# First full version of the layer in direct Bass: pool and short-conv mixer, PEER routing and expert gather, synchronised by hand across five engines

A Trainium2 kernel in raw Bass, reviewed for correctness before it was run.

## The reference

~~~python
import math, functools
import jax, jax.numpy as jnp
from jax import lax
import numpy as np
D_MODEL = 1024
BATCH = 1
SEQ = 1024
DEPTH = 1
N_META = 16
MIX_WIDTH = D_MODEL
MIX_A = MIX_WIDTH // 2
MIX_B = MIX_WIDTH - MIX_A
N_POOL_GROUPS = 4
POOL_GROUP_DIM = MIX_A // N_POOL_GROUPS
POOL_WINDOWS = (2, 4, 8, 16)
N_CONV_HEADS = 8
CONV_WIDTH = 3
MIX_IN = MIX_A + 3 * MIX_B
N_PEER_HEADS = 8
N_KEYS = 128
N_EXPERTS = N_KEYS * N_KEYS
D_QUERY = 256
D_QUERY_HALF = D_QUERY // 2
PEER_TOPK = 16
TOKEN_BLOCK = 128
EPS = 1e-6
kernel_name = "hymba_pool_shortconv_peer_layer"
def rmsnorm(x, g):
    xf = x.astype(jnp.float32)
    y = xf * lax.rsqrt(jnp.mean(xf * xf, axis=-1, keepdims=True) + EPS)
    return (y * g.astype(jnp.float32)).astype(x.dtype)
def causal_pool_minus_self(u, window):
    L = u.shape[1]
    uf = u.astype(jnp.float32)
    c = jnp.cumsum(uf, axis=1)
    c_shift = jnp.pad(c, ((0, 0), (window, 0), (0, 0)))[:, :L]
    count = jnp.minimum(jnp.arange(1, L + 1), window).astype(jnp.float32)
    mean = (c - c_shift) / count[None, :, None]
    return (mean - uf).astype(u.dtype)
def pool_mixer(a, pool_w, pool_scale):
    B, L, _ = a.shape
    groups = a.reshape(B, L, N_POOL_GROUPS, POOL_GROUP_DIM)
    pooled = jnp.stack([causal_pool_minus_self(groups[:, :, g], POOL_WINDOWS[g])
                        for g in range(N_POOL_GROUPS)], axis=2)
    y = jnp.einsum('blgc,gcd->blgd', pooled, pool_w)
    return y.reshape(B, L, MIX_A) * pool_scale
def short_conv_mixer(b_gate, c_gate, val, conv_w):
    u = c_gate * val
    L = u.shape[1]
    up = jnp.pad(u, ((0, 0), (CONV_WIDTH - 1, 0), (0, 0)))
    conv = up[:, 0:L] * conv_w[0]
    for k in range(1, CONV_WIDTH):
        conv = conv + up[:, k:k + L] * conv_w[k]
    return b_gate * conv
def peer_retrieve(xn, w_query, sub_keys):
    T = xn.shape[0]
    q = (xn @ w_query).reshape(T, N_PEER_HEADS, 2, D_QUERY_HALF)
    s = jnp.einsum('thpc,hpkc->thpk', q.astype(jnp.float32), sub_keys.astype(jnp.float32))
    s1, i1 = lax.top_k(s[:, :, 0], PEER_TOPK)
    s2, i2 = lax.top_k(s[:, :, 1], PEER_TOPK)
    cand_s = (s1[..., :, None] + s2[..., None, :]).reshape(T, N_PEER_HEADS, PEER_TOPK * PEER_TOPK)
    cand_i = (i1[..., :, None] * N_KEYS + i2[..., None, :]).reshape(T, N_PEER_HEADS, PEER_TOPK * PEER_TOPK)
    top_s, pos = lax.top_k(cand_s, PEER_TOPK)
    idx = jnp.take_along_axis(cand_i, pos, axis=-1)
    gates = jax.nn.softmax(top_s, axis=-1)
    return idx, gates
def peer_experts(xn, idx, gates, expert_u, expert_v):
    T, D = xn.shape
    HK = N_PEER_HEADS * PEER_TOPK
    pad = (-T) % TOKEN_BLOCK
    xb = jnp.pad(xn, ((0, pad), (0, 0))).reshape(-1, TOKEN_BLOCK, D)
    ib = jnp.pad(idx.reshape(T, HK), ((0, pad), (0, 0))).reshape(-1, TOKEN_BLOCK, HK)
    gb = jnp.pad(gates.reshape(T, HK), ((0, pad), (0, 0))).reshape(-1, TOKEN_BLOCK, HK)
    def block(args):
        xblk, iblk, gblk = args
        u = expert_u[iblk]
        v = expert_v[iblk]
        act = jax.nn.gelu(jnp.einsum('tkd,td->tk', u, xblk).astype(jnp.float32), approximate=False)
        return jnp.einsum('tk,tkd->td', (gblk * act).astype(v.dtype), v)
    out = lax.map(block, (xb, ib, gb))
    return out.reshape(-1, D)[:T].astype(xn.dtype)
def setup_inputs(seed: int = 0) -> dict:
    key = jax.random.key(seed)
    ks = jax.random.split(key, 16)
    f32 = jnp.float32
    nrm = lambda k, shape, scale: jax.random.normal(k, shape, f32) * scale
    gain = lambda k, shape: 1.0 + 0.02 * jax.random.normal(k, shape, f32)
    return {
        "x": jax.random.normal(ks[0], (BATCH, SEQ, D_MODEL), f32),
        "meta_tokens": nrm(ks[1], (N_META, D_MODEL), 1.0),
        "norm_mix_g": gain(ks[2], (DEPTH, D_MODEL)),
        "w_in": nrm(ks[3], (DEPTH, D_MODEL, MIX_IN), D_MODEL ** -0.5),
        "pool_w": nrm(ks[4], (DEPTH, N_POOL_GROUPS, POOL_GROUP_DIM, POOL_GROUP_DIM), POOL_GROUP_DIM ** -0.5),
        "pool_scale": 1.0 + 0.1 * jax.random.normal(ks[5], (DEPTH, MIX_A), f32),
        "conv_w": nrm(ks[6], (DEPTH, CONV_WIDTH, MIX_B), CONV_WIDTH ** -0.5),
        "norm_a_g": gain(ks[7], (DEPTH, MIX_A)),
        "norm_b_g": gain(ks[8], (DEPTH, MIX_B)),
        "w_out": nrm(ks[9], (DEPTH, MIX_WIDTH, D_MODEL), MIX_WIDTH ** -0.5),
        "norm_ffn_g": gain(ks[10], (DEPTH, D_MODEL)),
        "w_query": nrm(ks[11], (DEPTH, D_MODEL, N_PEER_HEADS * D_QUERY), D_MODEL ** -0.5),
        "sub_keys": nrm(ks[12], (DEPTH, N_PEER_HEADS, 2, N_KEYS, D_QUERY_HALF), D_QUERY_HALF ** -0.5),
        "expert_u": nrm(ks[13], (DEPTH, N_EXPERTS, D_MODEL), D_MODEL ** -0.5),
        "expert_v": nrm(ks[14], (DEPTH, N_EXPERTS, D_MODEL), 0.5),
        "norm_final_g": gain(ks[15], (D_MODEL,)),
    }
def reference(x, meta_tokens, norm_mix_g, w_in, pool_w, pool_scale, conv_w, norm_a_g, norm_b_g,
              w_out, norm_ffn_g, w_query, sub_keys, expert_u, expert_v, norm_final_g):
    B = x.shape[0]
    meta = jnp.broadcast_to(meta_tokens.astype(x.dtype)[None], (B, N_META, D_MODEL))
    h = jnp.concatenate([meta, x], axis=1)
    for layer in range(DEPTH):
        xn = rmsnorm(h, norm_mix_g[layer])
        proj = xn @ w_in[layer]
        a = proj[..., :MIX_A]
        b_gate = proj[..., MIX_A:MIX_A + MIX_B]
        c_gate = proj[..., MIX_A + MIX_B:MIX_A + 2 * MIX_B]
        val = proj[..., MIX_A + 2 * MIX_B:]
        ya = rmsnorm(pool_mixer(a, pool_w[layer], pool_scale[layer]), norm_a_g[layer])
        yb = rmsnorm(short_conv_mixer(b_gate, c_gate, val, conv_w[layer]), norm_b_g[layer])
        h = h + jnp.concatenate([ya, yb], axis=-1) @ w_out[layer]
        if layer == DEPTH - 1:
            h = h[:, N_META:]
        Bh, Lh, _ = h.shape
        xf = rmsnorm(h, norm_ffn_g[layer]).reshape(Bh * Lh, D_MODEL)
        idx, gates = peer_retrieve(xf, w_query[layer], sub_keys[layer])
        h = h + peer_experts(xf, idx, gates, expert_u[layer], expert_v[layer]).reshape(Bh, Lh, D_MODEL)
    return rmsnorm(h, norm_final_g)
_drawn_inputs = setup_inputs
def setup_inputs(seed=0):
    import zlib
    import numpy as np
    out = dict(_drawn_inputs(seed))
    spreads = {}
    factors = {'meta_tokens': 2.734,
     'norm_a_g': 30.076,
     'norm_b_g': 31.472,
     'norm_final_g': 23.553,
     'norm_ffn_g': 16.868}
    for name, (base, spread) in spreads.items():
        noise = np.random.default_rng([zlib.crc32(name.encode()), seed]).standard_normal(out[name].shape)
        drawn = base * np.exp(spread * noise) if base else spread * noise
        out[name] = __import__('jax').numpy.asarray(drawn.astype(out[name].dtype))
    for name, factor in factors.items():
        out[name] = (out[name] * factor).astype(out[name].dtype)
    return out
~~~

## The kernel

A first version; none has passed the check yet.

The kernel runs the whole layer on one core. It takes the sequence in two halves of 512 tokens (plus 16 lead-in columns) through norm, projection, pooling, short convolution, output projection, query and key scores, with four PSUM bank pairs rotating between TensorE and the engines that empty them. Residual rows, normalised rows and scores are parked in DRAM. A second loop then ranks keys per 128-token tile and gathers expert rows through a 16-slot ring, overlapping the ranking of the next tile with the expert arithmetic of the current one. Counting semaphores, some primed at the start, carry the ordering between engines.

~~~python
import concourse.bass as bass
from concourse import mybir
from concourse.alu_op_type import AluOpType as ALU
from contextlib import ExitStack
FP32 = mybir.dt.float32
U32 = mybir.dt.uint32
ACT = mybir.ActivationFunctionType
AX = mybir.AxisListType
P = 128
D = 1024
KD = D // P
SEQ, META = 1024, 16
HALVES = 2
HT = SEQ // HALVES
TT = HT // P
TILES = SEQ // P
COLS = HT + META
HB = COLS // 2
CT = 16
NG = 4
HEADS, KEYS, TOPK = 8, 128, 16
HP = 2 * HEADS
HK = HEADS * TOPK
SLOTW = 512
EPS = 1e-6
LOWEST = -3.0e38
RING = 16
CREDIT = RING
def program(nc, hT, x, w_in, w_out, w_query, sub_keys, pool_w, small, rows_g, expert_u, expert_v, out):
    h2_d = nc.dram_tensor("h2_scratch", (TILES, P, D), FP32, kind="Internal").ap()
    xf_d = nc.dram_tensor("xf_scratch", (TILES, P, D), FP32, kind="Internal").ap()
    s_d = nc.dram_tensor("score_scratch", (TILES, P, HP * KEYS), FP32, kind="Internal").ap()
    steps = ([("sumsq", 0, "act")] + [("proj", c, "act") for c in range(CT)]
             + [("pool", i, "act") for i in range(2)] + [("ynorm", 0, "act")]
             + [("outp", t, "dve") for t in range(TT)] + [("turn", t, "act") for t in range(TT)]
             + [("query", c, "act") for c in range(CT // 2)] + [("score", i, "act") for i in range(2 * TT)])
    NSTEP = len(steps)
    PAIRS = 4
    assert NSTEP % PAIRS == 0
    position = {(kind, i): n for n, (kind, i, _) in enumerate(steps)}
    per_half = {e: sum(s[2] == e for s in steps) for e in ("act", "dve")}
    def emptied_until(n):
        e = steps[n][2]
        return e, sum(s[2] == e for s in steps[:n + 1])
    LOADS = 10
    ctx = ExitStack()
    with ctx:
        def sb(name, shape, dt=FP32):
            return ctx.enter_context(nc.sbuf_tensor(name, shape, dt))
        def sem(name):
            return ctx.enter_context(nc.semaphore(name))
        arena = sb("arena", [P, 2 * KD * SLOTW + KD * HT + KD * COLS])
        wslot = [arena[:, i * KD * SLOTW:(i + 1) * KD * SLOTW].rearrange("p (k n) -> p k n", k=KD) for i in range(2)]
        o = 2 * KD * SLOTW
        yT = arena[:, o:o + KD * HT].rearrange("p (k t) -> p k t", k=KD)
        o += KD * HT
        xnT = arena[:, o:o + KD * COLS].rearrange("p (k t) -> p k t", k=KD)
        ring = arena[:, 0:RING * D].rearrange("p (r d) -> p r d", r=RING)
        proj = sb("proj", [P, CT, COLS])
        tA = sb("tA", [P, COLS])
        tB = sb("tB", [P, COLS])
        std = sb("std", [P, 2 * HT])
        rstd = sb("rstd", [P, 2 * HT])
        xt = sb("xt", [P, 2, D])
        h2b = sb("h2b", [P, 2, D])
        xfb = sb("xfb", [P, 2, D])
        junk = sb("junk", [P, 2, D])
        scores = sb("scores", [P, HP * KEYS])
        work = sb("work", [P, 2 * KEYS * 2])
        onehot = sb("onehot", [P, TOPK * TOPK])
        col = sb("col", [P, 16])
        smalls = sb("smalls", [P, 32])
        skT = sb("skT", [P, HP * KEYS])
        poolw = sb("poolw", [P, NG, P])
        grow = sb("grow", [P, 2, D])
        ident = sb("ident", [P, P])
        ones = sb("ones", [P, P])
        iota = sb("iota", [P, TOPK])
        tops = sb("tops", [P, HP, TOPK])
        topi = sb("topi", [P, HP, TOPK], U32)
        best = sb("best", [P, HEADS, TOPK])
        pos = sb("pos", [P, HEADS, TOPK], U32)
        digit = sb("digit", [P, 2, TOPK], U32)
        half_i = sb("half_i", [P, 2, HK])
        gexp = sb("gexp", [P, HEADS, TOPK])
        gsum = sb("gsum", [P, 2, HEADS])
        idx = sb("idx", [P, HK], U32)
        gates = sb("gates", [P, HK])
        dots = sb("dots", [P, HK])
        gelu = sb("gelu", [P, HK])
        weight = sb("weight", [P, HK])
        acc = sb("acc", [P, 2, D])
        psum = ctx.enter_context(nc.psum_tensor("pairs", [P, PAIRS, 2 * HT], FP32))
        g_mix, pscale = smalls[:, 0:8], smalls[:, 8:12]
        convw = smalls[:, 12:24].rearrange("p (w c) -> p w c", w=3)
        g_ab = smalls[:, 24:32]
        eps = col[:, 0:1]
        const_in = sem("const_in")
        const_dve = sem("const_dve")
        const_pool = sem("const_pool")
        w_loaded = [sem(f"w_loaded{i}") for i in range(2)]
        w_used = sem("w_used")
        xT_loaded = sem("xT_loaded")
        xt_loaded = [sem(f"xt_loaded{i}") for i in range(2)]
        squares = sem("squares")
        pe_step = sem("pe_step")
        act_emptied = sem("act_emptied")
        dve_emptied = sem("dve_emptied")
        emptied = {"act": act_emptied, "dve": dve_emptied}
        std_ready = sem("std_ready")
        xn_ready = sem("xn_ready")
        pooled = sem("pooled")
        conv_done = sem("conv_done")
        y_ready = sem("y_ready")
        xf_ready = sem("xf_ready")
        kept = [sem(f"kept{i}") for i in range(2)]
        scores_kept = sem("scores_kept")
        s_loaded = sem("s_loaded")
        s_used = sem("s_used")
        blk_loaded = sem("blk_loaded")
        blk_used = sem("blk_used")
        routed = sem("routed")
        shifted = sem("shifted")
        exped = sem("exped")
        row_in = [sem(f"row_in{i}") for i in range(RING)]
        rows_used = sem("rows_used")
        pool_go = sem("pool_go")
        gelu_done = sem("gelu_done")
        h3_ready = sem("h3_ready")
        root_done = sem("root_done")
        out_ready = sem("out_ready")
        out_kept = sem("out_kept")
        block = ctx.enter_context(nc.Block())
        @block.sync
        def _(sp):
            sp.dma_start(smalls[:], small).then_inc(const_in, 16)
            sp.dma_start(skT[:], sub_keys).then_inc(const_in, 16)
            sp.dma_start(poolw[:].rearrange("p g n -> p (g n)"), pool_w).then_inc(const_in, 16)
            sp.dma_start(grow[:].rearrange("p g n -> p (g n)"), rows_g).then_inc(const_in, 16)
            with sp.Fori(0, HALVES) as h:
                sp.wait_ge(pe_step, h * NSTEP + 1)
                sp.wait_ge(act_emptied, h * per_half["act"] + 1)
                sp.dma_start(xnT, hT[:, :, bass.ds(h * HT, COLS)]).then_inc(xT_loaded, 16)
                for n in range(LOADS):
                    sp.wait_ge(w_used, h * LOADS + n + 1)
                    src = w_in if n < 4 else w_out if n < 6 else w_query
                    c = (n if n < 4 else n - 4 if n < 6 else n - 6) * SLOTW
                    sp.dma_start(wslot[n % 2], src[:, :, c:c + SLOTW]).then_inc(w_loaded[n % 2], 16)
            with sp.Fori(0, TILES) as b:
                sp.wait_ge(s_used, b + 1)
                sp.wait_ge(scores_kept, 16 * TILES)
                sp.dma_start(scores[:], s_d[bass.ds(b, 1), :, :].rearrange("o p n -> (o p) n")).then_inc(s_loaded, 16)
                sp.wait_ge(blk_used, b + 1)
                sp.wait_ge(kept[0], 32 * TILES // 2)
                sp.wait_ge(kept[1], 32 * TILES // 2)
                sp.dma_start(xfb[:, 0, :], xf_d[bass.ds(b, 1), :, :].rearrange("o p n -> (o p) n")).then_inc(blk_loaded, 16)
                sp.dma_start(h2b[:, 0, :], h2_d[bass.ds(b, 1), :, :].rearrange("o p n -> (o p) n")).then_inc(blk_loaded, 16)
        @block.gpsimd
        def _(pool):
            pool.wait_ge(const_dve, 1)
            nc.gpsimd.affine_select(out=ident[:], in_=ident[:], compare_op=ALU.is_equal, fill=0.0, base=0,
                                    pattern=[[-1, P]], channel_multiplier=1).then_inc(const_pool, 1)
            nc.gpsimd.iota(iota[:], [[1, TOPK]], base=0, channel_multiplier=0,
                           allow_small_or_imprecise_dtypes=True).then_inc(const_pool, 1)
            with pool.Fori(0, HALVES) as h:
                for t in range(TT):
                    pool.wait_ge(xf_ready, h * TT + t + 1)
                    pool.sem_inc(pool_go, 1)
                    row = bass.ds(h * TT + t, 1)
                    pool.dma_start(h2_d[row, :, :].rearrange("o p n -> (o p) n"), h2b[:, t % 2, :]).then_inc(kept[t % 2], 16)
                    pool.dma_start(xf_d[row, :, :].rearrange("o p n -> (o p) n"), xfb[:, t % 2, :]).then_inc(kept[t % 2], 16)
                for t in range(TT):
                    _, until = emptied_until(position["score", 2 * t + 1])
                    pool.wait_ge(act_emptied, (h + 1) * per_half["act"] + until)
                    pool.sem_inc(pool_go, 1)
                    pool.dma_start(s_d[bass.ds(h * TT + t, 1), :, :].rearrange("o p n -> (o p) n"), scores[:]).then_inc(scores_kept, 16)
            with pool.Fori(0, TILES) as b:
                pool.wait_ge(routed, b + 1)
                pool.sem_inc(pool_go, 1)
                for n in range(2 * HK):
                    pool.wait_ge(rows_used, b * (2 * HK) + n + 1)
                    pool.sem_inc(pool_go, 1)
                    k = n % HK
                    nc.gpsimd.indirect_dma_start(
                        out=ring[:, n % RING, :], out_offset=None, in_=expert_u if n < HK else expert_v,
                        in_offset=bass.IndirectOffsetOnAxis(ap=idx[:, k:k + 1], axis=0)).then_inc(row_in[n % RING], 16)
        @block.tensor
        def _(pe):
            pe.sem_inc(w_used, 2)
            pe.sem_inc(pe_step, 1)
            pe.wait_ge(const_in, 64)
            pe.wait_ge(const_dve, 2)
            pe.wait_ge(const_pool, 2)
            with pe.Fori(0, HALVES) as h:
                def pair_free(n):
                    e, until = emptied_until((n - PAIRS) % NSTEP)
                    pe.wait_ge(emptied[e], (h + (n >= PAIRS)) * per_half[e] + until)
                load = [0]
                def next_slot():
                    n = load[0]
                    load[0] += 1
                    pe.wait_ge(w_loaded[n % 2], h * (16 * LOADS // 2) + 16 * (n // 2 + 1))
                    return wslot[n % 2]
                for n, (kind, i, _) in enumerate(steps):
                    pair = psum[:, n % PAIRS, :]
                    pair_free(n)
                    if kind == "sumsq":
                        pe.wait_ge(squares, h * 2 + 1)
                        for c in range(2):
                            for k in range(KD):
                                last = nc.tensor.matmul(pair[:, c * HT:c * HT + HB], ones[:], proj[:, k, c * HB:(c + 1) * HB],
                                                        start=(k == 0), stop=(k == KD - 1))
                    elif kind == "proj":
                        if i % 4 == 0:
                            w = next_slot()
                        for c in range(2):
                            for k in range(KD):
                                if i == 0 and c == 0:
                                    pe.wait_ge(xn_ready, h * KD + k + 1)
                                last = nc.tensor.matmul(pair[:, c * HT:c * HT + HB], w[:, k, (i % 4) * P:(i % 4 + 1) * P],
                                                        xnT[:, k, c * HB:(c + 1) * HB], start=(k == 0), stop=(k == KD - 1))
                        if i % 4 == 3:
                            pe.drain()
                            pe.sem_inc(w_used, 1)
                    elif kind == "pool":
                        for c in range(2):
                            pe.wait_ge(pooled, h * NG + 2 * i + c + 1)
                            last = nc.tensor.matmul(pair[:, c * HT:(c + 1) * HT], poolw[:, 2 * i + c, :], yT[:, 2 * i + c, :],
                                                    start=True, stop=True)
                    elif kind == "ynorm":
                        pe.wait_ge(squares, h * 2 + 2)
                        for c in range(2):
                            for k in range(NG):
                                last = nc.tensor.matmul(pair[:, c * HT:(c + 1) * HT], ones[:], xnT[:, c * NG + k, 0:HT],
                                                        start=(k == 0), stop=(k == NG - 1))
                    elif kind == "outp":
                        if i == 0:
                            wo = [next_slot(), next_slot()]
                            pe.wait_ge(y_ready, h * KD + KD)
                        for c in range(2):
                            for k in range(KD):
                                last = nc.tensor.matmul(pair[:, c * HT:(c + 1) * HT], yT[:, k, i * P:(i + 1) * P], wo[c][:, k, :],
                                                        start=(k == 0), stop=(k == KD - 1))
                        if i == TT - 1:
                            pe.drain()
                            pe.sem_inc(w_used, 2)
                    elif kind == "turn":
                        pe.wait_ge(xf_ready, h * TT + i + 1)
                        for k in range(KD):
                            last = nc.tensor.transpose(pair[:, k * P:(k + 1) * P], xfb[:, i % 2, k * P:(k + 1) * P], ident[:])
                    elif kind == "query":
                        if i == 0:
                            e, until = emptied_until(position["turn", TT - 1])
                            pe.wait_ge(emptied[e], (h + 1) * per_half[e] + until)
                        if i % 2 == 0:
                            w = next_slot()
                        for c in range(2):
                            m = (2 * i + c) % 4
                            for k in range(KD):
                                last = nc.tensor.matmul(pair[:, c * HT:(c + 1) * HT], w[:, k, m * P:(m + 1) * P], xnT[:, k, 0:HT],
                                                        start=(k == 0), stop=(k == KD - 1))
                        if i % 2 == 1:
                            pe.drain()
                            pe.sem_inc(w_used, 1)
                    elif kind == "score":
                        if i == 0:
                            e, until = emptied_until(position["query", CT // 2 - 1])
                            pe.wait_ge(emptied[e], (h + 1) * per_half[e] + until)
                        t, m = i // 2, i % 2
                        for c in range(HEADS):
                            hp = m * HEADS + c
                            last = nc.tensor.matmul(pair[:, c * KEYS:(c + 1) * KEYS], proj[:, hp, t * P:(t + 1) * P],
                                                    skT[:, hp * KEYS:(hp + 1) * KEYS], start=True, stop=True)
                    last.then_inc(pe_step, 1)
        @block.scalar
        def _(act):
            act.sem_inc(act_emptied, per_half["act"])
            act.wait_ge(const_in, 64)
            act.wait_ge(const_dve, 4)
            with act.Fori(0, HALVES) as h:
                def full(kind, i):
                    act.wait_ge(pe_step, h * NSTEP + position[kind, i] + 2)
                    return psum[:, position[kind, i] % PAIRS, :]
                act.wait_ge(dve_emptied, h * TT + TT)
                for t in range(2):
                    act.dma_start(xt[:, t, :], x[bass.ds(h * TT + t, 1), :, :].rearrange("o p n -> (o p) n")).then_inc(xt_loaded[t], 16)
                act.wait_ge(xT_loaded, h * 16 + 16)
                act.wait_ge(pe_step, h * NSTEP + 1)
                for k in range(KD):
                    last = nc.scalar.activation(proj[:, k, :], xnT[:, k, :], ACT.Square)
                last.then_inc(squares, 1)
                pair = full("sumsq", 0)
                nc.scalar.activation(std[:, 0:COLS].rearrange("p (c t) -> p c t", c=2),
                                     pair.rearrange("p (c t) -> p c t", c=2)[:, :, 0:HB], ACT.Sqrt,
                                     bias=eps, scale=1.0 / D).then_inc(act_emptied, 1)
                for i in range(CT):
                    pair = full("proj", i)
                    nc.scalar.activation(proj[:, i, :].rearrange("p (c t) -> p c t", c=2),
                                         pair.rearrange("p (c t) -> p c t", c=2)[:, :, 0:HB], ACT.Copy).then_inc(act_emptied, 1)
                for i in range(2):
                    pair = full("pool", i)
                    for c in range(2):
                        g = 2 * i + c
                        last = nc.scalar.activation(proj[:, g, 0:HT], pair[:, c * HT:(c + 1) * HT], ACT.Copy, scale=pscale[:, g:g + 1])
                    last.then_inc(act_emptied, 1)
                act.drain()
                for g in range(NG):
                    nc.scalar.activation(xnT[:, g, 0:HT], proj[:, g, 0:HT], ACT.Square)
                for g in range(NG):
                    act.wait_ge(conv_done, h * NG + g + 1)
                    last = nc.scalar.activation(xnT[:, NG + g, 0:HT], proj[:, 12 + g, 0:HT], ACT.Square)
                last.then_inc(squares, 1)
                pair = full("ynorm", 0)
                nc.scalar.activation(std[:], pair, ACT.Sqrt, bias=eps, scale=1.0 / (NG * P)).then_inc(act_emptied, 1)
                for t in range(TT):
                    act.wait_ge(dve_emptied, (h + 1) * TT + t + 1)
                    nc.scalar.activation(junk[:, t % 2, :], h2b[:, t % 2, :], ACT.Square, accum_out=col[:, 1 + t:2 + t])
                    act.drain()
                    nc.scalar.activation(col[:, 5 + t:6 + t], col[:, 1 + t:2 + t], ACT.Sqrt, bias=eps, scale=1.0 / D).then_inc(std_ready, 1)
                    if t < 2:
                        act.dma_start(xt[:, t, :], x[bass.ds(h * TT + t + 2, 1), :, :].rearrange("o p n -> (o p) n")).then_inc(xt_loaded[t], 16)
                for t in range(TT):
                    pair = full("turn", t)
                    nc.scalar.activation(xnT[:, :, t * P:(t + 1) * P], pair.rearrange("p (k t) -> p k t", k=KD), ACT.Copy).then_inc(act_emptied, 1)
                act.wait_ge(y_ready, h * KD + KD)
                for i in range(CT // 2):
                    pair = full("query", i)
                    nc.scalar.activation(proj[:, 2 * i:2 * i + 2, 0:HT], pair.rearrange("p (c t) -> p c t", c=2), ACT.Copy).then_inc(act_emptied, 1)
                for i in range(2 * TT):
                    pair = full("score", i)
                    if i % 2 == 0:
                        act.wait_ge(scores_kept, (h * TT + i // 2) * 16 + 16)
                    nc.scalar.activation(scores[:, (i % 2) * D:(i % 2 + 1) * D], pair, ACT.Copy).then_inc(act_emptied, 1)
            with act.Fori(0, TILES) as b:
                act.wait_ge(shifted, b + 1)
                nc.scalar.activation(gexp[:].rearrange("p h k -> p (h k)"), weight[:], ACT.Exp).then_inc(exped, 1)
                act.wait_ge(rows_used, b * (2 * HK) + CREDIT + HK)
                nc.scalar.activation(gelu[:], dots[:], ACT.Gelu).then_inc(gelu_done, 1)
                act.wait_ge(h3_ready, b + 1)
                nc.scalar.activation(junk[:, 1, :], acc[:, 0, :], ACT.Square, accum_out=col[:, 9:10])
                act.drain()
                nc.scalar.activation(col[:, 10:11], col[:, 9:10], ACT.Sqrt, bias=eps, scale=1.0 / D).then_inc(root_done, 1)
                act.wait_ge(out_ready, b + 1)
                act.dma_start(out[bass.ds(b, 1), :, :].rearrange("o p n -> (o p) n"), acc[:, 1, :]).then_inc(out_kept, 16)
            act.wait_ge(out_kept, 16 * TILES + 16)
        @block.vector
        def _(dve):
            nc.vector.memset(ident[:], 1.0).then_inc(const_dve, 1)
            nc.vector.memset(ones[:], 1.0).then_inc(const_dve, 1)
            nc.vector.memset(eps, EPS).then_inc(const_dve, 1)
            dve.sem_inc(const_dve, 1)
            dve.sem_inc(dve_emptied, per_half["dve"])
            dve.sem_inc(scores_kept, 16)
            dve.sem_inc(rows_used, CREDIT)
            dve.wait_ge(const_in, 64)
            with dve.Fori(0, HALVES) as h:
                def act_has(kind, i):
                    _, until = emptied_until(position[kind, i])
                    dve.wait_ge(act_emptied, (h + 1) * per_half["act"] + until)
                act_has("sumsq", 0)
                nc.vector.reciprocal(rstd[:, 0:COLS], std[:, 0:COLS])
                dve.drain()
                for k in range(KD):
                    nc.vector.scalar_tensor_tensor(out=xnT[:, k, :], in0=xnT[:, k, :], scalar=g_mix[:, k:k + 1],
                                                   in1=rstd[:, 0:COLS], op0=ALU.mult, op1=ALU.mult).then_inc(xn_ready, 1)
                for g in range(NG):
                    act_has("proj", g)
                    a = proj[:, g, :]
                    src, width = a, 1
                    for r in range(g + 1):
                        dst = (tA if r % 2 == 0 else tB)[:]
                        nc.vector.tensor_tensor(dst[:, 2 * width - 1:COLS], src[:, 2 * width - 1:COLS],
                                                src[:, width - 1:COLS - width], ALU.add)
                        dve.drain()
                        src, width = dst, 2 * width
                    nc.vector.scalar_tensor_tensor(out=yT[:, g, :], in0=src[:, META:COLS], scalar=1.0 / width,
                                                   in1=a[:, META:COLS], op0=ALU.mult, op1=ALU.subtract).then_inc(pooled, 1)
                    dve.drain()
                for g in range(NG):
                    act_has("proj", 12 + g)
                    b_gate, c_gate, val = (proj[:, 4 * q + g, :] for q in (1, 2, 3))
                    nc.vector.tensor_tensor(c_gate, c_gate, val, ALU.mult)
                    dve.drain()
                    nc.vector.tensor_scalar(tA[:, META:COLS], c_gate[:, META - 2:COLS - 2], convw[:, 0, g:g + 1], None, ALU.mult)
                    dve.drain()
                    nc.vector.scalar_tensor_tensor(out=tB[:, META:COLS], in0=c_gate[:, META - 1:COLS - 1], scalar=convw[:, 1, g:g + 1],
                                                   in1=tA[:, META:COLS], op0=ALU.mult, op1=ALU.add)
                    dve.drain()
                    nc.vector.scalar_tensor_tensor(out=tA[:, META:COLS], in0=c_gate[:, META:COLS], scalar=convw[:, 2, g:g + 1],
                                                   in1=tB[:, META:COLS], op0=ALU.mult, op1=ALU.add)
                    dve.drain()
                    nc.vector.tensor_tensor(val[:, 0:HT], b_gate[:, META:COLS], tA[:, META:COLS], ALU.mult).then_inc(conv_done, 1)
                act_has("ynorm", 0)
                nc.vector.reciprocal(rstd[:], std[:])
                dve.drain()
                for k in range(KD):
                    src = proj[:, k if k < NG else 8 + k, 0:HT]
                    r = rstd[:, 0:HT] if k < NG else rstd[:, HT:2 * HT]
                    nc.vector.scalar_tensor_tensor(out=yT[:, k, :], in0=src, scalar=g_ab[:, k:k + 1], in1=r,
                                                   op0=ALU.mult, op1=ALU.mult).then_inc(y_ready, 1)
                for t in range(TT):
                    n = position["outp", t]
                    dve.wait_ge(pe_step, h * NSTEP + n + 2)
                    dve.wait_ge(xt_loaded[t % 2], h * 32 + 16 * (t // 2) + 16)
                    dve.wait_ge(kept[t % 2], h * 64 + 32 * (t // 2) + 1 - 1 + 1)
                    nc.vector.tensor_tensor(h2b[:, t % 2, :], psum[:, n % PAIRS, :], xt[:, t % 2, :], ALU.add).then_inc(dve_emptied, 1)
                    dve.wait_ge(std_ready, h * TT + t + 1)
                    nc.vector.reciprocal(col[:, 11 + t % 2:12 + t % 2], col[:, 5 + t:6 + t])
                    dve.drain()
                    if t >= 2:
                        dve.wait_ge(pe_step, h * NSTEP + position["turn", t - 2] + 2)
                    nc.vector.scalar_tensor_tensor(out=xfb[:, t % 2, :], in0=h2b[:, t % 2, :], scalar=col[:, 11 + t % 2:12 + t % 2],
                                                   in1=grow[:, 0, :], op0=ALU.mult, op1=ALU.mult).then_inc(xf_ready, 1)
            def rank_keys(hp):
                s = scores[:, hp * KEYS:(hp + 1) * KEYS]
                rest = work[:, 0:KEYS]
                nc.vector.max(tops[:, hp, 0:8], s)
                dve.drain()
                nc.vector.max_index(topi[:, hp, 0:8], tops[:, hp, 0:8], s)
                nc.vector.match_replace(rest, tops[:, hp, 0:8], s, LOWEST)
                dve.drain()
                nc.vector.max(tops[:, hp, 8:16], rest)
                dve.drain()
                nc.vector.max_index(topi[:, hp, 8:16], tops[:, hp, 8:16], rest)
                dve.drain()
            def rank_pairs(hd):
                cand = work[:, 0:256]
                rest = work[:, 256:512]
                nc.vector.tensor_tensor(cand.rearrange("p (a b) -> p a b", a=TOPK),
                                        tops[:, 2 * hd, :].unsqueeze(2).to_broadcast([P, TOPK, TOPK]),
                                        tops[:, 2 * hd + 1, :].unsqueeze(1).to_broadcast([P, TOPK, TOPK]), ALU.add)
                dve.drain()
                nc.vector.max(best[:, hd, 0:8], cand)
                dve.drain()
                nc.vector.max_index(pos[:, hd, 0:8], best[:, hd, 0:8], cand)
                nc.vector.match_replace(rest, best[:, hd, 0:8], cand, LOWEST)
                dve.drain()
                nc.vector.max(best[:, hd, 8:16], rest)
                dve.drain()
                nc.vector.max_index(pos[:, hd, 8:16], best[:, hd, 8:16], rest)
                dve.drain()
                nc.vector.tensor_scalar(digit[:, 0, :], pos[:, hd, :], 4, None, ALU.logical_shift_right)
                nc.vector.tensor_scalar(digit[:, 1, :], pos[:, hd, :], TOPK - 1, None, ALU.bitwise_and)
                dve.drain()
                hot = onehot[:].rearrange("p (k a) -> p k a", k=TOPK)
                for side in range(2):
                    nc.vector.tensor_tensor(hot, digit[:, side, :].unsqueeze(2).to_broadcast([P, TOPK, TOPK]),
                                            iota[:].unsqueeze(1).to_broadcast([P, TOPK, TOPK]), ALU.is_equal)
                    dve.drain()
                    nc.vector.tensor_tensor(hot, hot, topi[:, 2 * hd + side, :].unsqueeze(1).to_broadcast([P, TOPK, TOPK]), ALU.mult)
                    dve.drain()
                    nc.vector.tensor_reduce(half_i[:, side, hd * TOPK:(hd + 1) * TOPK], hot, AX.X, ALU.add)
                    dve.drain()
            def hand_over():
                nc.vector.tensor_tensor(weight[:].rearrange("p (h k) -> p h k", h=HEADS), best[:],
                                        best[:, :, 0:1].to_broadcast([P, HEADS, TOPK]), ALU.subtract).then_inc(shifted, 1)
                nc.vector.scalar_tensor_tensor(out=idx[:], in0=half_i[:, 0, :], scalar=float(KEYS), in1=half_i[:, 1, :],
                                               op0=ALU.mult, op1=ALU.add).then_inc(routed, 1)
            def normalise(b):
                dve.wait_ge(exped, b + 1)
                nc.vector.tensor_reduce(gsum[:, 0, :], gexp[:], AX.X, ALU.add)
                dve.drain()
                nc.vector.reciprocal(gsum[:, 1, :], gsum[:, 0, :])
                dve.drain()
                nc.vector.tensor_tensor(gates[:].rearrange("p (h k) -> p h k", h=HEADS), gexp[:],
                                        gsum[:, 1, :].unsqueeze(2).to_broadcast([P, HEADS, TOPK]), ALU.mult)
                dve.drain()
            def expert_block(b, rank_next):
                normalise(b)
                dve.wait_ge(blk_loaded, b * 32 + 32)
                for n in range(2 * HK):
                    k = n % HK
                    if n == HK:
                        dve.wait_ge(gelu_done, b + 1)
                        nc.vector.tensor_tensor(weight[:], gelu[:], gates[:], ALU.mult)
                        dve.drain()
                    row = ring[:, n % RING, :]
                    dve.wait_ge(row_in[n % RING], b * (16 * 2 * HK // RING) + 16 * (n // RING) + 16)
                    dve.wait_ge(rows_used, b * (2 * HK) + n + CREDIT - 1)
                    if n < HK:
                        nc.vector.tensor_tensor_reduce(out=junk[:, n % 2, :], in0=row, in1=xfb[:, 0, :], scale=1.0, scalar=0.0,
                                                       op0=ALU.mult, op1=ALU.add, accum_out=dots[:, k:k + 1]).then_inc(rows_used, 1)
                    elif k < 2:
                        nc.vector.tensor_scalar(acc[:, k, :], row, weight[:, k:k + 1], None, ALU.mult).then_inc(rows_used, 1)
                    else:
                        nc.vector.scalar_tensor_tensor(out=acc[:, k % 2, :], in0=row, scalar=weight[:, k:k + 1], in1=acc[:, k % 2, :],
                                                       op0=ALU.mult, op1=ALU.add).then_inc(rows_used, 1)
                    if rank_next:
                        if n == 0:
                            dve.wait_ge(s_loaded, b * 16 + 32)
                        if n < HK and k % 8 == 7:
                            rank_keys(k // 8)
                            if k == HK - 1:
                                dve.sem_inc(s_used, 1)
                        if n >= HK and k % 16 == 15:
                            rank_pairs(k // 16)
                dve.drain()
                nc.vector.tensor_tensor(acc[:, 0, :], acc[:, 0, :], acc[:, 1, :], ALU.add)
                if rank_next:
                    hand_over()
                dve.drain()
                nc.vector.tensor_tensor(acc[:, 0, :], acc[:, 0, :], h2b[:, 0, :], ALU.add).then_inc(h3_ready, 1)
                dve.drain()
                dve.sem_inc(blk_used, 1)
                dve.wait_ge(root_done, b + 1)
                nc.vector.reciprocal(col[:, 13:14], col[:, 10:11])
                dve.drain()
                nc.vector.scalar_tensor_tensor(out=acc[:, 1, :], in0=acc[:, 0, :], scalar=col[:, 13:14], in1=grow[:, 1, :],
                                               op0=ALU.mult, op1=ALU.mult).then_inc(out_ready, 1)
                dve.wait_ge(out_kept, b * 16 + 32)
            dve.wait_ge(const_pool, 2)
            dve.sem_inc(out_kept, 16)
            dve.sem_inc(blk_used, 1)
            dve.sem_inc(s_used, 1)
            dve.wait_ge(s_loaded, 16)
            for hp in range(HP):
                rank_keys(hp)
            dve.sem_inc(s_used, 1)
            for hd in range(HEADS):
                rank_pairs(hd)
            hand_over()
            dve.drain()
            with dve.Fori(0, TILES - 1) as b:
                expert_block(b, True)
            expert_block(TILES - 1, False)
def kernel(x, meta_tokens, norm_mix_g, w_in, pool_w, pool_scale, conv_w, norm_a_g, norm_b_g, w_out, norm_ffn_g,
           w_query, sub_keys, expert_u, expert_v, norm_final_g):
    import numpy as np
    import concourse.bacc as bacc
    from concourse.bass_utils import run_bass_kernel_spmd
    a = lambda v: np.asarray(v)
    tiles_first = lambda w: np.ascontiguousarray(w.reshape(KD, P, -1).transpose(1, 0, 2))
    per_partition = lambda v: v.reshape(-1, P).T
    x2 = a(x)[0]
    h = np.concatenate([a(meta_tokens), x2], axis=0)
    small = np.concatenate([per_partition(a(norm_mix_g)[0]), per_partition(a(pool_scale)[0]),
                            per_partition(a(conv_w)[0].reshape(-1)), per_partition(a(norm_a_g)[0]),
                            per_partition(a(norm_b_g)[0])], axis=1)
    rows_g = np.concatenate([a(norm_ffn_g)[0], a(norm_final_g)])[None, :].repeat(P, axis=0)
    arrays = {
        "hT": tiles_first(h.T),
        "x": x2.reshape(TILES, P, D),
        "w_in": tiles_first(a(w_in)[0]),
        "w_out": tiles_first(a(w_out)[0]),
        "w_query": tiles_first(a(w_query)[0]),
        "sub_keys": a(sub_keys)[0].transpose(3, 0, 1, 2).reshape(P, HP * KEYS),
        "pool_w": a(pool_w)[0].transpose(1, 0, 2).reshape(P, NG * P),
        "small": small,
        "rows_g": rows_g,
        "expert_u": a(expert_u)[0],
        "expert_v": a(expert_v)[0],
    }
    arrays = {f"in_{n}": np.ascontiguousarray(v) for n, v in arrays.items()}
    nc = bacc.Bacc("TRN2", target_bir_lowering=False, num_devices=1)
    args = [nc.dram_tensor(n, v.shape, mybir.dt.from_np(v.dtype), kind="ExternalInput").ap() for n, v in arrays.items()]
    result = nc.dram_tensor("out", (TILES, P, D), FP32, kind="ExternalOutput").ap()
    program(nc, *args, result)
    r = run_bass_kernel_spmd(nc, [arrays], core_ids=[0])
    return r.results[0]["out"].reshape(1, SEQ, D)
~~~

## The check

The check is the build for the chip, then a run in the instruction-level simulator with its race detector on. The run must end, and the outputs must be finite and agree with the reference within bounds. The ways it can end:

A. it passes
B. a data race: two accesses to the same memory (SBUF, PSUM or DRAM) that nothing orders, a PSUM bank conflict among them
C. a semaphore race: a wait that different increments can meet, or an increment or clear that is not ordered with a wait and can change what the wait sees
D. deadlock or hang: instructions wait on each other for ever, whether the build finds the cycle, the simulator stops, or the run times out
E. NaN or inf turns up in an output or on the way
F. wrong values: finite, but they differ from the reference by more than the check allows
G. a read of memory that was never written or still holds another tile's data, or an access out of bounds
H. the build refuses the kernel: no space, an operand or instruction that the hardware rules do not allow, or a check of the builder such as low-precision accumulation
I. the chip stops the program with an error

## The review, before the run

**Space and build.** SBUF comes to about 187 KiB per partition, under the usable 208 KiB. PSUM is exactly 16 KiB. Every matmul output stays inside one bank (128, 264 or 512 columns). Operand forms look ordinary. Positional signatures such as `tensor_reduce(..., AX.X, ALU.add)` cannot be confirmed from the code.

**PSUM rotation.** There are 44 steps per half, 40 emptied by ScalarE and 4 by VectorE. The primes (`act_emptied` 40, `dve_emptied` 4, `pe_step` 1) match `pair_free` and `full`. For example, step 0 of half 1 waits for 77, which is 40 plus 37 emptied. Safe.

**Weights.** `w_used` gains 4 + 2 + 4 = 10 per half on a prime of 2. Each slot gets five loads, so 80 per half, as `next_slot` expects. Safe.

**Mixer.**
- The pooling recurrence reads only from column `width - 1`, which has been written.
- The conv slices start at `META - 2`.
- Same-engine reuse of `tA`, `tB` and `rstd` has drains between.
- Between engines, `xnT`, `proj` and `yT` are reused only after PE steps that follow their readers.

Up to `outp` nothing blocks.

**Constants.** `dve.sem_inc(const_dve, 1)` follows three memsets without a drain, while Pool waits for 1 and PE for 2. The Trainium skill (PSUM — Partial Sum Buffer) says sequencer increments do not signal completion of earlier engine work. The undrained increment could therefore stand in for a memset. This is a possible semaphore race, but in plain issue order the memsets count first.

**`kept`, the least trusted place.** Its only increments are the two Pool stores per tile, `.then_inc(kept[t % 2], 16)`. No engine primes it. VectorE waits before writing `h2b`:

`dve.wait_ge(kept[t % 2], h * 64 + 32 * (t // 2) + 1 - 1 + 1)`

At h = 0, t = 0 this is `kept[0] >= 1`. The stores that could raise it sit behind `pool.wait_ge(xf_ready, h * TT + t + 1)`, which is `xf_ready >= 1`. VectorE raises `xf_ready` only at the end of the same t = 0 body, after the wait. VectorE waits for Pool and Pool waits for VectorE.

The other engines then stop:
- ScalarE waits for `dve_emptied >= 5`, which stays at 4.
- PE finishes the four `outp` steps, whose pairs ScalarE had already emptied. It then stops at `turn` 0, waiting for that same `dve_emptied >= 5`.
- SP has issued loads 6 and 7 and waits for `w_used >= 9`, which the query steps would supply.

Nothing else increments `kept`, so the stall does not depend on timing. The bound without the final `+ 1` gives 0, 32, 64, 96 per buffer, which are exactly the stores of the previous use. With it, t = 2 would wait for 33 when only 32 can have arrived.

**Behind it, unreached.** `scores_kept` is primed with 16 and ends at 144, yet SP waits only for `16 * TILES` = 128. That value also releases ScalarE to write tile 7 into `scores` (h = 1, i = 6: 7·16 + 16). SP's reload of tile 0 would race with that write and with Pool's last store.

**Second loop.**
- Ring credit is consistent: gather n = 16 needs `rows_used` 17, so row 0 has been consumed.
- `row_in` gains 256 per slot per trip, matching its wait.
- `s_used`, `blk_used` and `out_kept` count out over eight tiles; the final wait of 144 is the exact total.

**Numerics.** All fp32; softmax subtracts the maximum; Gelu is the exact kind. No overflow seen before the stall.

Chances: A 1%, B 4%, C 5%, D 81%, E 1%, F 1%, G 1%, H 5%, I 1%.
Forecast: D

## The result

The version failed with a semaphore race.

~~~text
SemaphoreRace: Pool (I-148) waits for semaphore $101 const_dve >= 1, which can be met by DVE (I-3184) (incremented it to 1) and also by DVE (I-3187) (incremented it to 4): on hardware the wait may pass after either.
~~~

## The repair

A later version passed the same check. Against the failing version:

~~~diff
--- before.py
+++ after.py
@@ -139,13 +139,25 @@
             sp.dma_start(grow[:].rearrange("p g n -> p (g n)"), rows_g).then_inc(const_in, 16)
             with sp.Fori(0, HALVES) as h:
                 sp.wait_ge(pe_step, h * NSTEP + 1)
-                sp.wait_ge(act_emptied, h * per_half["act"] + 1)
                 sp.dma_start(xnT, hT[:, :, bass.ds(h * HT, COLS)]).then_inc(xT_loaded, 16)
                 for n in range(LOADS):
+                    if n == 6:
+                        for t in range(TT):
+                            sp.wait_ge(xf_ready, h * TT + t + 1)
+                            row = bass.ds(h * TT + t, 1)
+                            sp.dma_start(h2_d[row, :, :].rearrange("o p n -> (o p) n"), h2b[:, t % 2, :]).then_inc(kept[t % 2], 16)
+                            sp.dma_start(xf_d[row, :, :].rearrange("o p n -> (o p) n"), xfb[:, t % 2, :]).then_inc(kept[t % 2], 16)
                     sp.wait_ge(w_used, h * LOADS + n + 1)
                     src = w_in if n < 4 else w_out if n < 6 else w_query
                     c = (n if n < 4 else n - 4 if n < 6 else n - 6) * SLOTW
                     sp.dma_start(wslot[n % 2], src[:, :, c:c + SLOTW]).then_inc(w_loaded[n % 2], 16)
+                for t in range(TT):
+                    _, until = emptied_until(position["score", 2 * t + 1])
+                    sp.wait_ge(act_emptied, (h + 1) * per_half["act"] + until)
+                    sp.dma_start(s_d[bass.ds(h * TT + t, 1), :, :].rearrange("o p n -> (o p) n"), scores[:]).then_inc(scores_kept, 16)
+                sp.wait_ge(scores_kept, h * (16 * TT) + 16 * TT)
+                sp.wait_ge(kept[0], h * 64 + 64)
+                sp.wait_ge(kept[1], h * 64 + 64)
             with sp.Fori(0, TILES) as b:
                 sp.wait_ge(s_used, b + 1)
                 sp.wait_ge(scores_kept, 16 * TILES)
@@ -162,18 +174,6 @@
                                     pattern=[[-1, P]], channel_multiplier=1).then_inc(const_pool, 1)
             nc.gpsimd.iota(iota[:], [[1, TOPK]], base=0, channel_multiplier=0,
                            allow_small_or_imprecise_dtypes=True).then_inc(const_pool, 1)
-            with pool.Fori(0, HALVES) as h:
-                for t in range(TT):
-                    pool.wait_ge(xf_ready, h * TT + t + 1)
-                    pool.sem_inc(pool_go, 1)
-                    row = bass.ds(h * TT + t, 1)
-                    pool.dma_start(h2_d[row, :, :].rearrange("o p n -> (o p) n"), h2b[:, t % 2, :]).then_inc(kept[t % 2], 16)
-                    pool.dma_start(xf_d[row, :, :].rearrange("o p n -> (o p) n"), xfb[:, t % 2, :]).then_inc(kept[t % 2], 16)
-                for t in range(TT):
-                    _, until = emptied_until(position["score", 2 * t + 1])
-                    pool.wait_ge(act_emptied, (h + 1) * per_half["act"] + until)
-                    pool.sem_inc(pool_go, 1)
-                    pool.dma_start(s_d[bass.ds(h * TT + t, 1), :, :].rearrange("o p n -> (o p) n"), scores[:]).then_inc(scores_kept, 16)
             with pool.Fori(0, TILES) as b:
                 pool.wait_ge(routed, b + 1)
                 pool.sem_inc(pool_go, 1)
@@ -276,7 +276,7 @@
         def _(act):
             act.sem_inc(act_emptied, per_half["act"])
             act.wait_ge(const_in, 64)
-            act.wait_ge(const_dve, 4)
+            act.wait_ge(const_dve, 3)
             with act.Fori(0, HALVES) as h:
                 def full(kind, i):
                     act.wait_ge(pe_step, h * NSTEP + position[kind, i] + 2)
@@ -328,8 +328,8 @@
                     nc.scalar.activation(proj[:, 2 * i:2 * i + 2, 0:HT], pair.rearrange("p (c t) -> p c t", c=2), ACT.Copy).then_inc(act_emptied, 1)
                 for i in range(2 * TT):
                     pair = full("score", i)
-                    if i % 2 == 0:
-                        act.wait_ge(scores_kept, (h * TT + i // 2) * 16 + 16)
+                    if i % 2 == 0 and i > 0:
+                        act.wait_ge(scores_kept, h * (16 * TT) + 16 * (i // 2))
                     nc.scalar.activation(scores[:, (i % 2) * D:(i % 2 + 1) * D], pair, ACT.Copy).then_inc(act_emptied, 1)
             with act.Fori(0, TILES) as b:
                 act.wait_ge(shifted, b + 1)
@@ -342,15 +342,13 @@
                 nc.scalar.activation(col[:, 10:11], col[:, 9:10], ACT.Sqrt, bias=eps, scale=1.0 / D).then_inc(root_done, 1)
                 act.wait_ge(out_ready, b + 1)
                 act.dma_start(out[bass.ds(b, 1), :, :].rearrange("o p n -> (o p) n"), acc[:, 1, :]).then_inc(out_kept, 16)
-            act.wait_ge(out_kept, 16 * TILES + 16)
+            act.wait_ge(out_kept, 16 * TILES)
         @block.vector
         def _(dve):
             nc.vector.memset(ident[:], 1.0).then_inc(const_dve, 1)
             nc.vector.memset(ones[:], 1.0).then_inc(const_dve, 1)
             nc.vector.memset(eps, EPS).then_inc(const_dve, 1)
-            dve.sem_inc(const_dve, 1)
             dve.sem_inc(dve_emptied, per_half["dve"])
-            dve.sem_inc(scores_kept, 16)
             dve.sem_inc(rows_used, CREDIT)
             dve.wait_ge(const_in, 64)
             with dve.Fori(0, HALVES) as h:
@@ -402,7 +400,8 @@
                     n = position["outp", t]
                     dve.wait_ge(pe_step, h * NSTEP + n + 2)
                     dve.wait_ge(xt_loaded[t % 2], h * 32 + 16 * (t // 2) + 16)
-                    dve.wait_ge(kept[t % 2], h * 64 + 32 * (t // 2) + 1 - 1 + 1)
+                    if t >= 2:
+                        dve.wait_ge(kept[t % 2], h * 64 + 32 * (t // 2))
                     nc.vector.tensor_tensor(h2b[:, t % 2, :], psum[:, n % PAIRS, :], xt[:, t % 2, :], ALU.add).then_inc(dve_emptied, 1)
                     dve.wait_ge(std_ready, h * TT + t + 1)
                     nc.vector.reciprocal(col[:, 11 + t % 2:12 + t % 2], col[:, 5 + t:6 + t])
@@ -507,9 +506,8 @@
                 dve.drain()
                 nc.vector.scalar_tensor_tensor(out=acc[:, 1, :], in0=acc[:, 0, :], scalar=col[:, 13:14], in1=grow[:, 1, :],
                                                op0=ALU.mult, op1=ALU.mult).then_inc(out_ready, 1)
-                dve.wait_ge(out_kept, b * 16 + 32)
+                dve.wait_ge(out_kept, b * 16 + 16)
             dve.wait_ge(const_pool, 2)
-            dve.sem_inc(out_kept, 16)
             dve.sem_inc(blk_used, 1)
             dve.sem_inc(s_used, 1)
             dve.wait_ge(s_loaded, 16)
~~~

## Which parts matter

Each of these was run through the same check:

- only the part of the repair at lines 351 to 353 (from `dve.sem_inc(const_dve, 1)`) of the failing version: deadlocked ("DeadlockException: Deadlock detected! / simulate(): machine quiescent with 41 timeline(s) still parked — deadlock: /   core 0 I-160: parked on SemWait { wait: SyncWait { sync_type: semaphore, id: 118, ant_name: Some("xf_ready"), wait_mode: sem_ge_reg, wait_value: None, wait_reg: Some("Pool_tmp_157") }, receive_overhead_ns: 8 }")
- the repair without its part at lines 142 to 145 (from `sp.wait_ge(act_emptied, h * per_half["act"] + 1)`) of the failing version: deadlocked ("DeadlockException: Deadlock detected! / simulate(): machine quiescent with 8 timeline(s) still parked — deadlock: /   core 0 I-113: parked on SemWait { wait: SyncWait { sync_type: semaphore, id: 105, ant_name: Some("w_used"), wait_mode: sem_ge_reg, wait_value: None, wait_reg: Some("SP_tmp_110") }, receive_overhead_ns: 0 }")
- the repair without its part at lines 149 to 176 (from `with sp.Fori(0, TILES) as b:`) of the failing version: failed with a data race ("RaceCondition: Single-core race (core 0) / WRITE(h2_scratch) without proper synchronization with prior op WRITE(h2_scratch) that updates kept0 to 16, but this WRITE only waited on kept0 >= 0. Both are SDMA packets (numbered per (queue, engine) ring, over the whole run, in the order their producers registered them): prior is packets on HWDGE queue of SP (qSPDynamicHW) engines 0,1,2,3,4,5,6,7,8,9,10,11,12,13,14,15 (#11 on engine 0); current is packets on SWDGE queue 0 (qPoolDynamic) engines 0,1,2,3,4,5,6,7,8,9,10,11,12,13,14,15 (#0 on engine 0): different ")
- the repair without its part at lines 279 to 279 (from `act.wait_ge(const_dve, 4)`) of the failing version: deadlocked ("DeadlockException: Deadlock detected! / simulate(): machine quiescent with 41 timeline(s) still parked — deadlock: /   core 0 I-2053: parked on DeviceAcquire { device: Engine { engine: PE, component: WAIT_STAGE }, role: OTHER, parts: DeviceParts { mask: 65535, mode: 0 } }")
- the repair without its part at lines 331 to 345 (from `if i % 2 == 0:`) of the failing version: deadlocked ("DeadlockException: Deadlock detected! / simulate(): machine quiescent with 39 timeline(s) still parked — deadlock: /   core 0 I-234: parked on SemWait { wait: SyncWait { sync_type: semaphore, id: 126, ant_name: Some("routed"), wait_mode: sem_ge_reg, wait_value: None, wait_reg: Some("Pool_tmp_231") }, receive_overhead_ns: 8 }")
- the repair without its part at lines 405 to 512 (from `dve.wait_ge(kept[t % 2], h * 64 + 32 * (t // 2) + 1 - 1 + 1)`) of the failing version: deadlocked ("DeadlockException: Deadlock detected! / simulate(): machine quiescent with 8 timeline(s) still parked — deadlock: /   core 0 I-234: parked on SemWait { wait: SyncWait { sync_type: semaphore, id: 126, ant_name: Some("routed"), wait_mode: sem_ge_reg, wait_value: None, wait_reg: Some("Pool_tmp_231") }, receive_overhead_ns: 8 }")

## Why

**The fault.** Four VectorE instructions raise `const_dve`: three memsets, each with `.then_inc(const_dve, 1)`, and then `dve.sem_inc(const_dve, 1)`. There is no drain before the last one. Pool's first instruction is `pool.wait_ge(const_dve, 1)`, which should mean that the memset of `ident` has finished.

The tool names two increments that can meet this wait. I-3184 took the count to 1, so it is the memset of `ident`. I-3187 took it to 4, and with only four increments in the program that is the bare `sem_inc`.

In the simulated run the bare increment came last. A memset's increment fires when the memset completes. A bare increment runs on the sequencer, which waits only until earlier work has been dispatched. On hardware it may therefore be the first to land, and a count of 1 need not mean that `ident` is written. The two later memsets are not named. That fits VectorE completing its own instructions in order, though the message does not say so.

By the code, `pe.wait_ge(const_dve, 2)` has the same weakness for `ones`. `act.wait_ge(const_dve, 4)` does not, since it needs all four. The tool names neither.

**What removes it.** Deleting `dve.sem_inc(const_dve, 1)` does. The run with only that part (lines 351 to 353, which also drop the `scores_kept` prime) no longer reports the race. This is a cure, since all three remaining increments are memset completions on one in-order engine, so 1, 2 and 3 each name a definite memset.

The needed partner is `act.wait_ge(const_dve, 3)`, because a wait for 4 can no longer be met. The repair without that line deadlocks. The same unmet wait is present in the run with only lines 351 to 353. There ScalarE stops before its first loop, so nothing downstream can raise `xf_ready`, on which Pool is reported parked. That run therefore does not isolate any other deadlock. The two edits alone, with everything else left, were not run.

**Other lines of the repair.** They do not bear on this message.

- **`kept`.** The repair without lines 405 to 512 deadlocks. In code order VectorE meets `kept[0] >= 1` before the instruction that raises `xf_ready`. The stores that raise `kept` stand behind `xf_ready >= 1`. Each holds the other. In that part only the `kept` wait closes a cycle, because its `out_kept` prime and wait still match. The failing version contains the same cycle with Pool as the storing engine, but stopped earlier.
- **Primes of `scores_kept` and `out_kept`.** They were removed, and the waits that counted them were lowered or skipped. Without lines 331 to 345 ScalarE waits for a first 16 that no longer comes, and the run deadlocks. By reading, the old prime also let SP's `16 * TILES` pass one store early. No run shows that.
- **Stores moved from Pool to SP.** The two parts belong together. Without lines 142 to 145 the stores are missing and the run deadlocks. Without lines 149 to 176 both engines store, and the run reports a data race on `h2_scratch`.

The evidence does not settle whether the move to SP was necessary, nor whether dropping SP's `act_emptied` wait mattered by itself, since it shares a part with the new stores. A `dve.drain()` before the bare increment might also serve; not run.

## On a chip

It could do harm: if the bare increment lands first, Pool's in-place `affine_select` may read `ident` before the memset, or the memset may overwrite its result, and any transpose that reads it would use a wrong identity. This rests on the code and on the Trainium skill page "PSUM — Partial Sum Buffer", which says a sequencer instruction's increment can fire while earlier engine work is still in flight. No chip run is shown, and this version would by reading hang on `kept` before its first transpose anyway.

## The review in hindsight

The review named the cause and chose another letter. Under **Constants** it wrote: "The undrained increment could therefore stand in for a memset. This is a possible semaphore race, but in plain issue order the memsets count first." The last clause went wrong. It took the order of one run as the answer, while the check runs a race detector that asks which increments could meet a wait. The rule cited just before it was enough to decide the case: a bare increment after undrained memsets, and a wait for 1 that either kind can satisfy.

It also did not ask which fault comes first. `pool.wait_ge(const_dve, 1)` is Pool's first instruction and the increments are VectorE's first four. The `kept` wait lies after the projection, the mixer and the first output projection step of the first half. Even with both faults certain, the semaphore race is met earlier, so 5% for C was far too low.

The deadlock was found correctly. The run of the repair without lines 405 to 512 deadlocks, and the arithmetic on the final `+ 1` agrees with the repaired bound, which the repair applies for `t >= 2`.

## What to carry to other kernels

Where one semaphore is raised by engine instructions with `.then_inc` and then by a bare `sem_inc` on the same engine, check for a drain before the bare one. Without it, and without a wait that covers the earlier work, the increment need not follow that work, and a wait that needs only some of those increments can be met by the wrong one, even if the simulated run happens to count in program order. When such an increment is removed, lower every wait that counted it, or the kernel can deadlock, as the repair without line 279 did. When two faults are present, work out which the machine reaches first before naming the failure.
